# A change to a kernel

A Trainium2 kernel in raw Bass. Each change is traced through the code before it is run; then its result is given, and at the end why.

## The inputs

From the reference program:

~~~python
D_MODEL = 1024
BATCH = 1
SEQ = 512
DEPTH = 2
DEC_BATCH = 8
DEC_SEQ = 8
PAST_LEN = 4096
PAGE_SIZE = 128
D_FF = 2816
EPS = 1e-6
CHUNK = 128
A_GROUPS = 4
A_WIDTH = 512
A_GW = A_WIDTH // A_GROUPS
POOL_WINDOWS = (2, 4, 8, 16)
B_GROUPS = 4
B_WIDTH = 512
B_GW = B_WIDTH // B_GROUPS
POOL_BUF = 15
C_HEADS = 4
C_DQK = 128
C_DV = 256
C_QK_WIDTH = C_HEADS * C_DQK
C_V_WIDTH = C_HEADS * C_DV
MLSTM_CHUNK = 128
N_BRANCH = 3
IN_SPLITS = (A_WIDTH, A_WIDTH, B_WIDTH, C_QK_WIDTH, C_QK_WIDTH, C_V_WIDTH, C_V_WIDTH, C_HEADS, C_HEADS, N_BRANCH * D_MODEL)
IN_COLS = 7688
kernel_name = 'hybrid_gmlp_pool_mlstm_decoder_step'
_drawn_inputs = setup_inputs
def setup_inputs(seed: int = 0) -> dict:
    key = jax.random.key(seed)
    keys = jax.random.split(key, 32)
    ks = [keys[i] for i in range(32)]
    def nrm(shape, scale):
        return jax.random.normal(ks.pop(), shape, jnp.float32) * scale
    def gain(shape):
        return 1.0 + nrm(shape, 0.05)
    inp = {}
    inp['x_prompt'] = nrm((BATCH, SEQ, D_MODEL), 1.0)
    inp['x_sample'] = nrm((DEC_BATCH, DEC_SEQ, D_MODEL), 1.0)
    inp['state_pool'] = nrm((DEPTH, DEC_BATCH, POOL_BUF, B_WIDTH), 1.0)
    inp['state_mlstm_C'] = nrm((DEPTH, DEC_BATCH, C_HEADS, C_DV, C_DQK), 0.1)
    inp['state_mlstm_n'] = nrm((DEPTH, DEC_BATCH, C_HEADS, C_DQK), 0.3)
    inp['state_mlstm_m'] = nrm((DEPTH, DEC_BATCH, C_HEADS), 0.5)
    inp['ffn1_norm_pre'] = gain((DEPTH, D_MODEL))
    inp['ffn1_w_in'] = nrm((DEPTH, D_MODEL, 2 * D_FF), D_MODEL ** -0.5)
    inp['ffn1_w_down'] = nrm((DEPTH, D_FF, D_MODEL), D_FF ** -0.5)
    inp['ffn1_norm_post'] = gain((DEPTH, D_MODEL))
    inp['mix_norm_pre'] = gain((DEPTH, D_MODEL))
    inp['w_in'] = nrm((DEPTH, D_MODEL, IN_COLS), D_MODEL ** -0.5)
    inp['gmlp_ln_g'] = gain((DEPTH, A_WIDTH))
    inp['gmlp_ln_b'] = nrm((DEPTH, A_WIDTH), 0.02)
    inp['gmlp_w_s'] = nrm((DEPTH, A_GROUPS, CHUNK, CHUNK), CHUNK ** -0.5)
    inp['gmlp_b_s'] = 1.0 + nrm((DEPTH, A_GROUPS, CHUNK), 0.1)
    inp['pool_w'] = nrm((DEPTH, B_GROUPS, B_GW, B_GW), B_GW ** -0.5)
    inp['pool_scale'] = gain((DEPTH, B_WIDTH))
    inp['mlstm_i_bias'] = nrm((DEPTH, C_HEADS), 0.1)
    inp['mlstm_f_bias'] = 3.0 + nrm((DEPTH, C_HEADS), 0.5)
    inp['mlstm_norm_g'] = gain((DEPTH, C_V_WIDTH))
    inp['proj_a'] = nrm((DEPTH, A_WIDTH, D_MODEL), A_WIDTH ** -0.5)
    inp['proj_b'] = nrm((DEPTH, B_WIDTH, D_MODEL), B_WIDTH ** -0.5)
    inp['proj_c'] = nrm((DEPTH, C_V_WIDTH, D_MODEL), C_V_WIDTH ** -0.5)
    inp['w_out'] = nrm((DEPTH, D_MODEL, D_MODEL), D_MODEL ** -0.5)
    inp['mix_norm_post'] = gain((DEPTH, D_MODEL))
    inp['ffn2_norm_pre'] = gain((DEPTH, D_MODEL))
    inp['ffn2_w_in'] = nrm((DEPTH, D_MODEL, 2 * D_FF), D_MODEL ** -0.5)
    inp['ffn2_w_down'] = nrm((DEPTH, D_FF, D_MODEL), D_FF ** -0.5)
    inp['ffn2_norm_post'] = gain((DEPTH, D_MODEL))
    return inp
def setup_inputs(seed=0):
    import zlib
    import numpy as np
    out = dict(_drawn_inputs(seed))
    spreads = {}
    factors = {'gmlp_ln_b': 2.896}
    for name, (base, spread) in spreads.items():
        noise = np.random.default_rng([zlib.crc32(name.encode()), seed]).standard_normal(out[name].shape)
        drawn = base * np.exp(spread * noise) if base else spread * noise
        out[name] = jnp.asarray(drawn.astype(out[name].dtype))
    for name, factor in factors.items():
        out[name] = (out[name] * factor).astype(out[name].dtype)
    return out
~~~

## The kernel

This version passes the check below. Parts that the changes do not touch are left out, as marked.

~~~python
from contextlib import ExitStack
import concourse.bass as bass
from concourse import mybir
ALU = mybir.AluOpType
ACT = mybir.ActivationFunctionType
AX = mybir.AxisListType
F32 = mybir.dt.float32
F32R = mybir.dt.float32r
I32 = mybir.dt.int32
P = 128
EPS = 1e-6
NEG = -1e30
POOL_WINDOWS = (2, 4, 8, 16)
def trunk_program(nc, a, o):
    DEPTH, D, TWO_FF = a["ffn1_w_in"].shape
    SEQ = a["x_prompt"].shape[1]
    DB, DS = a["x_sample"].shape[0:2]
    NS = DB * DS
    T = SEQ + NS
    H = T // 2
    DF = TWO_FF // 2
    KD = D // P
    FT = DF // P
    AT = a["gmlp_ln_g"].shape[1] // P
    BT = a["pool_scale"].shape[1] // P
    HEADS, DV, DK = a["state_mlstm_C"].shape[2:5]
    CT_ = HEADS * DV // P
    VH = DV // P
    BUF = a["state_pool"].shape[2]
    NC = SEQ // P
# ... lines 31 to 33 left out
    Z_U, Z_V, Z_B, Z_Q, Z_K, Z_VAL, Z_O = 0, 4, 8, 12, 16, 20, 28
    NZ = 36
    COL_I, COL_F, COL_G = NZ * P, NZ * P + HEADS, NZ * P + 2 * HEADS
    Z_RUNS = [(Z_Q, 16), (Z_V, 4), (Z_U, 4), (Z_B, 4), (Z_O, 8)]
    Z_ORDER = [t0 + i for t0, n in Z_RUNS for i in range(n)]
    HEAD_START = 16
    CHUNK_O = 5
    CHUNK_END = NZ - (8 - CHUNK_O)
    CHUNKS = [min(8, FT - c) for c in range(0, FT, 8)]
    NCH = len(CHUNKS)
    Q_FFN1 = 0
    Q_DOWN1 = Q_FFN1 + FT
    Q_MIX = Q_DOWN1 + KD * NCH // 2
    Q_GATE = Q_MIX + 1 + NZ // 2
# ... lines 48 to 50 left out
    SLOT_USES = Q_DOWN2 + KD * NCH // 2
    PAIRS = 2 * FT + 3 * KD
    G_FFN = (0, FT + 3 * KD)
    G_MIX = FT
    DVE_STEPS = 125
    with ExitStack() as ctx:
# ... lines 57 to 60 left out
        def place(name, shape, dt, at):
            size = 4
            for s in shape[1:]:
                size *= s
            assert base <= at and at + size <= top, (name, at, size, top)
            return nc.alloc_sbuf_tensor_at(name, shape, dt, offset=at)
        TB = 4 * T
# ... lines 68 to 70 left out
        R_AT = RING_AT + 3 * 2 * KD * P * 4
        TAIL_AT = R_AT + NZ * TB
        R_END = R_AT + 2 * 22 * TB
        C_AT = R_END
# ... lines 75 to 85 left out
        a_hi = place("a_hi", [P, AT, T], F32R, R_AT + Z_V * TB)
        a_lo = place("a_lo", [P, AT, T], F32R, TAIL_AT)
        b_hi = place("b_hi", [P, BT, T], F32R, TAIL_AT + AT * TB)
        b_lo = place("b_lo", [P, BT, T], F32R, R_AT + Z_U * TB)
        c_hi = place("c_hi", [P, CT_, T], F32R, R_AT + Z_Q * TB)
        c_lo = place("c_lo", [P, CT_, T], F32R, R_AT + Z_VAL * TB)
        merged_hi = place("merged_hi", [P, KD, T], F32R, R_AT + Z_O * TB)
# ... lines 93 to 97 left out
        cursor = [C_AT]
        def small(name, shape, dt=F32):
            n = 4
            for s in shape[1:]:
                n *= s
            t = place(name, shape, dt, cursor[0])
            cursor[0] += (n + 31) // 32 * 32
            return t
# ... lines 106 to 114 left out
        NGAIN = 6 * KD + BT + CT_
        gains = small("gains", [P, DEPTH * NGAIN])
        gain = small("gain", [P, NGAIN])
# ... lines 118 to 121 left out
        G_POOL, G_HEAD = 6 * KD, 6 * KD + BT
        TMP = cursor[0]
        gate_act = [place(f"gate_act{i}", [P, T], F32, TMP + i * TB) for i in range(2)]
        prod = [place(f"prod{i}", [P, T], F32, TMP + (2 + i) * TB) for i in range(2)]
        sq = [place(f"sq{i}", [P, T], F32, TMP + (4 + i) * TB) for i in range(2)]
# ... lines 127 to 130 left out
        cursor[0] = TMP
# ... lines 132 to 160 left out
        cursor[0] = R_AT + (Z_O + CHUNK_O) * TB
# ... lines 162 to 166 left out
        assert cursor[0] <= TAIL_AT
        cursor[0] = (TAIL_AT + (2 * DB * DK + DB * VE) * 4 + 31) // 32 * 32
        s_vt = small("s_vt", [NS, VE])
        s_kw = small("s_kw", [NS, DK])
        s_den = small("s_den", [NS, 1])
        s_rec = small("s_rec", [NS, 1])
# ... lines 173 to 179 stand in the diff
        ws_s = small("ws_s", [NS, AT, NS])
# ... lines 181 to 188 stand in the diff
        seg = small("seg", [P, WID])
        win_a = small("win_a", [P, WID])
        win_b = small("win_b", [P, WID])
        prev_raw = small("prev_raw", [DB * BUF, BT * P])
# ... lines 193 to 199 stand in the diff
        def halves(t2):
            return t2.rearrange("p (b n) -> p b n", b=2)
        raw = [sem("raw0"), sem("raw1")]
        hi = [sem("hi0"), sem("hi1")]
        lo = [sem("lo0"), sem("lo1")]
        mm = [sem("mm0"), sem("mm1")]
# ... lines 206 to 217 left out
        merge1 = sem("merge1")
# ... lines 219 to 228 left out
        gated = sem("gated")
# ... lines 230 to 236 left out
        z_out = sem("z_out")
# ... lines 238 to 288 left out
        c0_done = [sem("c0_done0"), sem("c0_done1")]
# ... lines 290 to 293 left out
        wsT_s = sem("wsT_s")
# ... lines 295 to 299 left out
        ln_std = sem("ln_std")
        vn_sb = sem("vn_sb")
        vn_done = sem("vn_done")
        mix_ps = sem("mix_ps")
        a_sb = sem("a_sb")
        prev_in = sem("prev_in")
        pw_in = sem("pw_in")
        prev_ps = sem("prev_ps")
        prev_sb = sem("prev_sb")
        prow_ps = sem("prow_ps")
        prow_sb = sem("prow_sb")
        prow_done = sem("prow_done")
# ... lines 312 to 314 left out
        pmix_ps = sem("pmix_ps")
        b_sb = sem("b_sb")
        a_hi_s = sem("a_hi_s")
        a_lo_s = sem("a_lo_s")
        b_hi_s = sem("b_hi_s")
        b_lo_s = sem("b_lo_s")
        o_sig = sem("o_sig")
        c_sb = sem("c_sb")
        c_hi_s = sem("c_hi_s")
        c_lo_s = sem("c_lo_s")
        sig_s = sem("sig_s")
        merged_s = sem("merged_s")
        merged_hi_s = sem("merged_hi_s")
# ... lines 328 to 331 left out
        def cols(w, l, k0, kt, c0_, n=P):
            return w[bass.ds(l, 1), k0 * P:(k0 + kt) * P, bass.ds(c0_, n)].rearrange("a (k p) n -> p (a k) n", p=P)
# ... lines 334 to 336 left out
        def apart(eng):
            eng.sem_inc(passed, 1)
# ... lines 339 to 341 left out
        def _(sp):
            def load(j, q, kt, src, n=P):
                sp.wait_ge(lo[j], q + 1)
                sp.dma_start(w_raw[:, j, 0:kt, 0:n], src).then_inc(raw[j], 16)
# ... lines 346 to 354 left out
            with sp.Fori(0, DEPTH) as l:
                q0 = l * SLOT_USES
                ffn(l, a["ffn1_w_in"], a["ffn1_w_down"], q0 + Q_FFN1)
                load(0, q0 + Q_MIX, KD, cols(a["w_in"], l, 0, KD, COL_I, HEADS), HEADS)
                load(1, q0 + Q_MIX, KD, cols(a["w_in"], l, 0, KD, COL_F, HEADS), HEADS)
                n0_ = 0
                for t0, cnt in Z_RUNS:
                    with sp.Fori(0, cnt // 2) as i:
                        for j in range(2):
                            load(j, q0 + Q_MIX + 1 + n0_ // 2 + i, KD,
# ... lines 365 to 372 stand in the diff
                    for j in range(2):
                        load(j, q0 + Q_OUT + i, KD, cols(a["w_out"], l, 0, KD, i * 2 * P + j * P))
                ffn(l, a["ffn2_w_in"], a["ffn2_w_down"], q0 + Q_FFN2)
        @block.gpsimd
        def _(pool):
# ... lines 378 to 385 left out
            pool.memset(w_hi[:, 0, :, :].bitcast(F32), 0.0).then_inc(mm[0], 1)
            pool.memset(w_hi[:, 1, :, :].bitcast(F32), 0.0).then_inc(mm[1], 1)
# ... lines 388 to 396 left out
            pool.affine_select(out=block01[:, :], in_=block01[:, :], compare_op=ALU.is_ge, fill=0.0, base=0,
                               pattern=[[-DS, DB]], channel_multiplier=1).then_inc(s_const, 1)
            pool.affine_select(out=last01[:, :], in_=last01[:, :], compare_op=ALU.not_equal, fill=1.0,
                               base=1 - DS, pattern=[[-DS, DB]], channel_multiplier=1).then_inc(s_const, 1)
            pool.wait_ge(s_const, 13)
            m3 = mask_s[:, :].rearrange("p (b t) -> p b t", b=DB)
            pool.affine_select(out=m3, in_=m3, compare_op=ALU.is_ge, fill=NEG, base=0,
                               pattern=[[-DS, DB], [0, DS]], channel_multiplier=1).then_inc(s_const, 1)
            pool.affine_select(out=block01[:, :], in_=block01[:, :], compare_op=ALU.is_ge, fill=0.0, base=DS - 1,
                               pattern=[[DS, DB]], channel_multiplier=-1).then_inc(s_const, 1)
            def lo_part(j, q, kt, n=P):
                pool.wait_ge(hi[j], q + 1)
                pool.tensor_tensor(w_lo[:, j, 0:kt, 0:n], w_raw[:, j, 0:kt, 0:n],
                                   w_hi[:, j, 0:kt, 0:n].bitcast(F32), ALU.subtract).then_inc(lo[j], 1)
            def ffn(q0):
# ... lines 412 to 414 left out
                with pool.Fori(0, KD // 2) as i:
                    for n in range(2 * NCH):
                        lo_part(n % 2, q0 + FT + i * NCH + n // 2, CHUNKS[n % NCH])
            with pool.Fori(0, DEPTH) as l:
                q0 = l * SLOT_USES
                ffn(q0 + Q_FFN1)
                lo_part(0, q0 + Q_MIX, KD, HEADS)
                lo_part(1, q0 + Q_MIX, KD, HEADS)
                with pool.Fori(0, NZ // 2) as i:
# ... lines 424 to 432 stand in the diff
                ffn(q0 + Q_FFN2)
        @block.tensor
        def _(pe):
            def transpose(out, in_, n):
                return pe.transpose(out, in_, ident[0:n, 0:n])
            def unit(j, q, kt, n_ps, rhs_hi, rhs_lo, k0=0, first=True, last=True):
                pe.wait_ge(lo[j], q + 2)
                for k in range(kt):
                    for part, (w, r) in enumerate(((w_hi, rhs_hi), (w_hi, rhs_lo), (w_lo, rhs_hi))):
                        for b in range(2):
                            ins = pe.matmul(ps[:, 2 * n_ps + b, 0:H], w[:, j, k, :],
                                            r(k0 + k)[:, b * H:(b + 1) * H],
                                            start=first and k == 0 and part == 0,
                                            stop=last and k == kt - 1 and part == 2)
                ins.then_inc(mm[j], 1)
            def first_units(l, s, q, n_ps):
                for j in range(2):
                    pe.wait_ge(lo[j], q + 2)
                for k in range(KD):
                    pe.wait_ge(h_lo_s, (l * 3 + s) * KD + k + 1)
                    for j in range(2):
# ... lines 454 to 457 left out
                        if k == KD - 1:
                            ins.then_inc(mm[j], 1)
            hh = lambda k: h_hi[:, k, :]
            hl = lambda k: h_lo[:, k, :]
# ... lines 462 to 466 left out
            def pre_norm(l, s):
                nb = l * 3 + s
                for k in range(KD):
                    pe.wait_ge(x_sq, nb * KD + k + 1)
                    sum_rows(3, sq[k % 2][:, :], k == 0, k == KD - 1).then_inc(x_ss, 1)
# ... lines 472 to 511 left out
            with pe.Fori(0, DEPTH) as l:
# ... lines 513 to 518 left out
                def z_tile(n, i=0, pair_=None, left=1):
                    pe.wait_ge(z_out, l * NZ + n + 2 * i + 2 - left)
                    unit(n % 2, q0 + Q_MIX + 1 + n // 2 + i, KD, n % 2 if pair_ is None else pair_, hh, hl)
# ... lines 522 to 531 left out
                for ch in range(NC + 1):
                    t0, n = tokens(ch)
# ... lines 534 to 547 left out
                zn = HEAD_START
                n = P
                for ch in range(NC):
                    h = ch
                    t0 = ch * P
                    cc = l * NC + ch
# ... lines 554 to 643 left out
                    pe.wait_ge(cu_sb, hs * VH + 1)
                    c0_update(1)
                    pe.wait_ge(st_sb, l * NC + ch + 1)
                    pe.wait_ge(hc_sb, cc + 1)
# ... lines 648 to 652 left out
                    pe.wait_ge(cu_sb, (hs + 1) * VH)
# ... lines 654 to 661 left out
                for i in range(HEADS * VH):
                    h, vh = i // VH, i % VH
# ... lines 664 to 671 left out
                for ch in range(NC + 1):
                    t0, n = tokens(ch)
# ... lines 674 to 676 left out
                    for g in range(AT):
                        ins = transpose(ps[0:n, bk, g * P:(g + 1) * P], z[:, Z_V + g, t0:t0 + n], P)
                    ins.then_inc(av_ps, 1)
                pe.wait_ge(wsT_s, l + 1)
                pe.matmul(ps[0:NS, 6, 0:AT * DS], rep8[:, :], wsT[0:DS, :, 0:DS], start=True, stop=True)\
                    .then_inc(wss_ps, 1)
# ... lines 683 to 689 stand in the diff
                    pe.wait_ge(vn_sb, cc + 1)
                    if ch >= 2:
                        pe.wait_ge(a_sb, cc - 1)
                    for g in range(AT):
                        out = ps[:, bk, g * n:(g + 1) * n]
                        if ch < NC:
                            bias, weights = bs_row[0:1, g, :], wsT[:, g, :]
                        else:
                            bias, weights = bs_row[0:1, g:g + 1, 0:DS].broadcast_to([1, DB, DS]), ws_s[:, g, :]
                            out_b = out.rearrange("p (b t) -> p b t", b=DB)
                        pe.matmul(out if ch < NC else out_b, ones[0:1, :], bias, start=g == 0, stop=False,
                                  skip_group_check=True)
# ... lines 702 to 739 stand in the diff
                apart(pe)
                out_tiles(l, 1, q0 + Q_OUT, [KD], lambda k: merged_hi[:, k, :],
                          lambda k: (merged_lo0 if k < KD // 2 else merged_lo1)[:, k % (KD // 2), :])
                post_norm(l, 1)
                pre_norm(l, 2)
# ... lines 745 to 747 left out
            for ch in range(NC + 1):
                t0, n = tokens(ch)
# ... lines 750 to 756 left out
        def _(act):
# ... lines 758 to 765 left out
            def pre_norm(l, s):
                nb = l * 3 + s
                for k in range(KD):
# ... lines 769 to 771 left out
                    act.activation(sq[k % 2][:, :], xT[:, k, :], ACT.Square).then_inc(x_sq, 1)
                root(2 * nb)
                for k in range(KD):
                    act.wait_ge(h_f, nb * KD + k + 1)
                    act.activation(h_hi[:, k, :], prod[k % 2][:, :], ACT.Copy).then_inc(h_hi_s, 1)
            def hi_part(j, q):
                act.wait_ge(raw[j], (q + 1) * 16)
                act.wait_ge(mm[j], q + 1)
                act.activation(w_hi[:, j, :, :], w_raw[:, j, :, :], ACT.Copy).then_inc(hi[j], 1)
# ... lines 781 to 813 left out
            for ch in range(NC + 1):
                t0, n = tokens(ch)
# ... lines 816 to 828 left out
            for ch in range(NC + 1):
                t0, n = tokens(ch)
# ... lines 831 to 839 left out
            with act.Fori(0, DEPTH) as l:
                link = Link(l)
# ... lines 842 to 848 left out
                lsl = bass.ds(l, 1)
# ... lines 850 to 859 left out
                def z_tile(n, t, i=0, pair_=None):
                    hi_part(n % 2, q0 + Q_MIX + 1 + n // 2 + i + 1)
                    dst = z[:, bass.ds(t + 2 * i, 1), :].rearrange("p a (b n) -> p (a b) n", b=2)
                    act.activation(dst, pair(n % 2 if pair_ is None else pair_), ACT.Copy).then_inc(z_out, 1)
# ... lines 864 to 887 left out
                zn = HEAD_START
                for ch in range(NC):
                    h = ch
                    t0, n = ch * P, P
                    cc = l * NC + ch
# ... lines 893 to 940 left out
                    def store_c0(vh):
                        act.wait_ge(cu_sb, hs * VH + vh + 1)
                        dst = o["C_sample"][lsl, :, h, vh * P:(vh + 1) * P, :]
                        act.dma_start(dst.rearrange("a b v k -> v (a b) k"), c0[:, vh, :, :]).then_inc(c0_done[vh], 16)
# ... lines 945 to 948 left out
                    act.wait_ge(hct_ps, cc + 1)
# ... lines 950 to 954 left out
                    act.activation(z[:, Z_VAL + VH * h:Z_VAL + VH * (h + 1), SEQ:T],
                                   ps[:, 2, 0:VH * NS].rearrange("p (c n) -> p c n", c=VH), ACT.Copy).then_inc(s_ht_sb, 1)
                    if h < HEADS - 1:
                        act.wait_ge(c0_done[0], 16 * (hs + 1))
# ... lines 959 to 962 left out
                act.activation(nT_out[:, :], ps[0:HEADS, 6, 0:P], ACT.Copy).then_inc(cT_sb, 1)
# ... lines 964 to 966 left out
                act.dma_start(o["n_prompt"][lsl, 0].rearrange("a h k -> (a h) k"), nT_out[:, :]).then_inc(c_done, 16)
                act.dma_start(o["n_sample"][lsl].rearrange("a b h k -> (a b) (h k)"), n0[:, :]).then_inc(n_done, 16)
                act.wait_ge(n_done, 16 * (l + 1))
                act.dma_start(ws_raw[:, :, :], a["gmlp_w_s"][lsl].rearrange("a g t s -> t (a g) s")).then_inc(a_in, 16)
                act.dma_start(bs_row[:, :, :], a["gmlp_b_s"][lsl]).then_inc(a_in, 16)
                act.dma_start(ln_gb[:, 0, :], a["gmlp_ln_g"][lsl, :].broadcast_to([P, AT * P])).then_inc(a_in, 16)
                act.dma_start(ln_gb[:, 1, :], a["gmlp_ln_b"][lsl, :].broadcast_to([P, AT * P])).then_inc(a_in, 16)
                act.wait_ge(c_done, 32 * (l + 1))
                act.dma_start(prev_raw[:, :], a["state_pool"][lsl].rearrange("a b r c -> (a b r) c")).then_inc(prev_in, 16)
                act.dma_start(o["pool_sample"][lsl, :, 0:BUF - DS, :], a["state_pool"][lsl, :, DS:BUF, :]).then_inc(prow_done, 16)
                for ch in range(NC + 1):
                    t0, n = tokens(ch)
                    bk = (4, 5, 4, 5, 7)[ch]
                    act.wait_ge(av_ps, l * (NC + 1) + ch + 1)
# ... lines 981 to 1004 stand in the diff
                    act.activation(seg[:, BUF:BUF + SEQ], z[:, Z_B + g, 0:SEQ], ACT.Copy)
                    ss = seg[:, BUF + SEQ:WID].rearrange("p (b r) -> p b r", b=DB)
# ... lines 1007 to 1029 stand in the diff
                            act.activation(merged_hi[:, bass.ds(2 * i + m2, 1), :].rearrange("p a n -> p (a n)"),
                                           sq[m2][:, :], ACT.Copy).then_inc(merged_hi_s, 1)
                out_tiles(l, 1, q0 + Q_OUT, 1)
                root(2 * (l * 3 + 1) + 1)
                pre_norm(l, 2)
                ffn(l, 1, q0 + Q_FFN2)
                root(2 * (l * 3 + 2) + 1)
            for ch in range(NC + 1):
                t0, n = tokens(ch)
                act.wait_ge(xo_ps, ch + 1)
                act.activation(x_in[0:n, ch, 0:512], ps[0:n, 2 * (ch % 3), :], ACT.Copy)
                act.activation(x_in[0:n, ch, 512:1024], ps[0:n, 2 * (ch % 3) + 1, :], ACT.Copy).then_inc(xo_sb, 1)
                act.wait_ge(xo_sb, ch + 1)
                dst = o["y_prompt"][0, t0:t0 + n, :] if ch < NC else o["y_sample"].rearrange("b t d -> (b t) d")
                act.dma_start(dst, x_in[0:n, ch, :]).then_inc(xo_done, 16)
# ... lines 1045 to 1048 left out
            act.wait_ge(vn_done, 16 * DEPTH)
            act.wait_ge(prow_done, 48 * DEPTH)
            for vh in range(VH):
                act.wait_ge(c0_done[vh], 16 * HEADS * DEPTH)
        @block.vector
        def _(dve):
# ... lines 1055 to 1063 left out
            def recip_root(n_ps, ri):
                dve.tensor_scalar(halves(rstd[:, :]), pair(n_ps), 1.0 / D, EPS, ALU.mult, ALU.add).then_inc(rs_var, 1)
                dve.wait_ge(rs_sqrt, ri + 1)
                dve.reciprocal(rstd[:, :], rstd[:, :]).then_inc(rs_inv, 1)
# ... lines 1068 to 1129 left out
            with dve.Fori(0, DEPTH) as l:
                link = Link(l)
# ... lines 1132 to 1210 left out
                for ch in range(NC):
                    h = ch
                    t0, n = ch * P, P
                    cc = l * NC + ch
                    hs = l * HEADS + h
                    inter, w_in = tok_exp[:, ch, 0:HEADS], tok_exp[:, ch, 64:64 + HEADS]
# ... lines 1217 to 1239 left out
                    dve.wait_ge(qk_ps, cc + 1)
                    dve.wait_ge(dt_sb, cc + 1)
                    dve.scalar_tensor_tensor(out=wt[:, :, :], in0=ps[:, 4, :].rearrange("p (h t) -> p h t", h=HEADS),
                                             scalar=QK_SCALE, in1=dt_[:, :, :], op0=ALU.mult, op1=ALU.mult).then_inc(wt_sb, 1)
                    link(c0_decay(1))
                    def two_heads(r):
# ... lines 1246 to 1249 left out
                        dve.tensor_tensor(num[:, hr, :], num[:, hr, :], ps[:, 4:6, 0:VE], ALU.add).then_inc(num_sb, 1)
# ... lines 1251 to 1256 left out
                    dve.tensor_tensor(s_num[:, :], s_num[:, :], ps[0:NS, 2, 0:VE], ALU.add).then_inc(s_num_sb, 1)
# ... lines 1258 to 1264 left out
                    def c0_add(vh):
                        dve.wait_ge(cu_ps, hs * VH + vh + 1)
                        cv = c0[:, vh, :, :]
                        dve.tensor_tensor(cv, cv, ps[:, 2:4, :].rearrange("p b (c k) -> p (b c) k", k=DK),
                                          ALU.add).then_inc(cu_sb, 1)
                    c0_add(0)
                    dve.wait_ge(st_ps, l * NC + ch + 1)
                    link(dve.tensor_tensor(state[:, :, :], state[:, :, :],
                                           decay[:, :, ch:ch + 1].broadcast_to([P, HEADS, VE]), ALU.mult))
# ... lines 1274 to 1280 stand in the diff
                                         op0=ALU.is_ge, op1=ALU.mult).then_inc(wsT_s, 1)
                dve.wait_ge(wss_ps, l + 1)
                for g in range(AT):
                    rep = ps[0:NS, 6, g * DS:(g + 1) * DS].unsqueeze(1).broadcast_to([NS, DB, DS])
                    dve.scalar_tensor_tensor(out=ws_s[:, g, :].rearrange("p (b t) -> p b t", b=DB),
                                             in0=mask_s[:, :].rearrange("p (b t) -> p b t", b=DB), scalar=-0.5, in1=rep,
                                             op0=ALU.is_ge, op1=ALU.mult)
                for ch in range(NC + 1):
                    _, n = tokens(ch)
                    dve.wait_ge(av_sb, l * (NC + 1) + ch + 1)
                    link(dve.bn_stats(ln_stats[0:n, ch, :], vn[0:n, ch, :]), True)
# ... lines 1292 to 1317 stand in the diff
                    for j in range(g + 1):
                        dst = bufs[j % 2]
                        first += step
                        link(dve.tensor_tensor(dst[:, first:WID], src[:, first:WID], src[:, first - step:WID - step], ALU.add))
                        src, step = dst, 2 * step
                    if g:
                        dve.wait_ge(pmix_ps, gg)
                    dve.scalar_tensor_tensor(out=pooled[:, 16:SEQ], in0=src[:, BUF + 16:BUF + SEQ], scalar=1.0 / w,
                                             in1=seg[:, BUF + 16:BUF + SEQ], op0=ALU.mult, op1=ALU.subtract)
                    sview = lambda t_: t_[:, BUF + SEQ:WID].rearrange("p (b r) -> p b r", b=DB)[:, :, BUF:BUF + DS]
                    dve.scalar_tensor_tensor(out=pooled[:, SEQ:T].rearrange("p (b t) -> p b t", b=DB), in0=sview(src),
                                             scalar=1.0 / w, in1=sview(seg), op0=ALU.mult, op1=ALU.subtract)
# ... lines 1330 to 1375 stand in the diff
                out_tiles(l, 1)
                post_norm(l, 1)
                pre_norm(l, 2)
                ffn(l, 1)
                post_norm(l, 2)
                assert link.n == DVE_STEPS, link.n
# ... lines 1382 to 1407 left out
~~~

## The check

Each version is built for the chip and then run in the instruction-level simulator with its race detector on. The run must end, and the outputs must be finite and agree with the reference within bounds. A version can fail by a data race, a semaphore race, a deadlock, NaN or inf, wrong values, a read of memory that it has not written, or a refusal by the build. The simulator fills memory that was never written with NaN and refuses most reads of bytes that still belong to an earlier tile.

## Change 1, to the kernel above

~~~diff
--- before.py
+++ after.py
@@ -173,7 +173,7 @@
         s_ss = small("s_ss", [NS, 1])
         s_var = small("s_var", [NS, 1])
         assert cursor[0] <= R_END
-        cursor[0] = TMP
+        cursor[0] = TMP + 2 * TB
         ln_gb = small("ln_gb", [P, 2, AT * P])
         ws_raw = small("ws_raw", [P, AT, P])
         wsT = small("wsT", [P, AT, P])
@@ -181,8 +181,8 @@
         bs_row = small("bs_row", [1, AT, P])
         vn = small("vn", [P, NC + 1, AT * P])
         ln_stats = small("ln_stats", [P, NC + 1, 6])
-        ln_mv = small("ln_mv", [P, NC + 1, 2])
-        ln_rstd = small("ln_rstd", [P, NC + 1])
+        ln_mvr = small("ln_mvr", [P, 3 * (NC + 1)])
+        ln_mv, ln_rstd = ln_mvr[:, 0:2 * (NC + 1)].rearrange("p (c v) -> p c v", v=2), ln_mvr[:, 2 * (NC + 1):]
         pool_rows_p = small("pool_rows_p", [BUF, BT * P])
         WID = BUF + SEQ + DB * (BUF + DS)
         cursor[0] = TAIL_AT
@@ -193,7 +193,7 @@
         prevT = small("prevT", [P, BT, DB * BUF])
         pooled = small("pooled", [P, T])
         pool_rows_s = small("pool_rows_s", [NS, BT * P])
-        pool_w = place("pool_w_sb", [P, BT, P], F32, TMP + 4096)
+        pool_w = place("pool_w_sb", [P, BT, P], F32, TMP + 2 * TB + 4096)
         ps = ctx.enter_context(nc.psum_tensor("ps", [P, 8, 512], F32))
         def pair(n):
             return ps[:, 2 * n:2 * n + 2, 0:H]
@@ -365,8 +365,11 @@
                                  cols(a["w_in"], l, 0, KD, (t0 + j) * P + i * 2 * P))
                     n0_ += cnt
                 with sp.Fori(0, KD) as m:
-                    for br, (w, kt) in enumerate((("proj_a", AT), ("proj_b", BT), ("proj_c", CT_))):
-                        q = q0 + Q_GATE + 3 * m + br
+                    load(0, q0 + Q_GATE + m, KD, cols(a["w_in"], l, 0, KD, COL_G + 2 * D + m * P))
+                    load(1, q0 + Q_GATE + m, CT_, cols(a["proj_c"], l, 0, CT_, m * P))
+                with sp.Fori(0, KD) as m:
+                    for br, (w, kt) in enumerate((("proj_a", AT), ("proj_b", BT))):
+                        q = q0 + Q_GATE + KD + 2 * m + br
                         load(0, q, KD, cols(a["w_in"], l, 0, KD, COL_G + br * D + m * P))
                         load(1, q, kt, cols(a[w], l, 0, kt, m * P))
                 with sp.Fori(0, KD // 2) as i:
@@ -424,9 +427,12 @@
                     for j in range(2):
                         lo_part(j, q0 + Q_MIX + 1 + i, KD)
                 with pool.Fori(0, KD) as m:
-                    for br, kt in enumerate((AT, BT, CT_)):
-                        lo_part(0, q0 + Q_GATE + 3 * m + br, KD)
-                        lo_part(1, q0 + Q_GATE + 3 * m + br, kt)
+                    lo_part(0, q0 + Q_GATE + m, KD)
+                    lo_part(1, q0 + Q_GATE + m, CT_)
+                with pool.Fori(0, KD) as m:
+                    for br, kt in enumerate((AT, BT)):
+                        lo_part(0, q0 + Q_GATE + KD + 2 * m + br, KD)
+                        lo_part(1, q0 + Q_GATE + KD + 2 * m + br, kt)
                 with pool.Fori(0, KD // 2) as i:
                     for j in range(2):
                         lo_part(j, q0 + Q_OUT + i, KD)
@@ -683,7 +689,7 @@
                 while zn < NZ:
                     z_tile(zn)
                     zn += 1
-                for ch in range(NC + 1):
+                def mix_a(ch):
                     t0, n = tokens(ch)
                     cc = l * (NC + 1) + ch
                     bk = 4 + ch % 2
@@ -702,38 +708,61 @@
                         ins = pe.matmul(out, vn[0:n, ch, g * P:(g + 1) * P], weights, start=False,
                                         stop=g == AT - 1, skip_group_check=True)
                     ins.then_inc(mix_ps, 1)
-                pe.wait_ge(prev_in, 16 * (l + 1))
-                apart(pe)
-                NPREV = DB * BUF
-                pe.wait_ge(z_out, l * NZ + NZ + 2)
-                for g in range(BT):
-                    transpose(ps[:, 6, g * NPREV:(g + 1) * NPREV], prev_raw[:, g * P:(g + 1) * P], NPREV)
-                for g in range(BT):
-                    transpose(ps[0:BUF, 7, g * P:(g + 1) * P], z[:, Z_B + g, SEQ - BUF:SEQ], P)
-                for g in range(BT):
-                    ins = transpose(ps[0:NS, 0, g * P:(g + 1) * P], z[:, Z_B + g, SEQ:T], P)
-                ins.then_inc(prow_ps, 1)
-                pe.wait_ge(pw_in, 16 * (l + 1))
-                pe.wait_ge(prow_sb, l + 1)
-                for g in range(BT):
+                def rows_b():
+                    pe.wait_ge(prev_in, 16 * (l + 1))
+                    pe.wait_ge(a_sb, l * (NC + 1) + NC)
+                    apart(pe)
+                    NPREV = DB * BUF
+                    for g in range(BT):
+                        transpose(ps[:, 6, g * NPREV:(g + 1) * NPREV], prev_raw[:, g * P:(g + 1) * P], NPREV)
+                    for g in range(BT):
+                        transpose(ps[0:BUF, 7, g * P:(g + 1) * P], z[:, Z_B + g, SEQ - BUF:SEQ], P)
+                    for g in range(BT):
+                        ins = transpose(ps[0:NS, 5, g * P:(g + 1) * P], z[:, Z_B + g, SEQ:T], P)
+                    ins.then_inc(prow_ps, 1)
+                def mix_b(g):
                     gg = l * BT + g
+                    if g == 0:
+                        pe.wait_ge(pw_in, 16 * (l + 1))
+                        pe.wait_ge(prow_sb, l + 1)
+                    else:
+                        pe.wait_ge(b_sb, gg)
                     pe.wait_ge(pooled_s, gg + 1)
                     for b in range(2):
                         ins = pe.matmul(ps[:, 6 + b, 0:H], pool_w[:, g, :], pooled[:, b * H:(b + 1) * H],
                                         start=True, stop=True)
                     ins.then_inc(pmix_ps, 1)
-                    pe.wait_ge(b_sb, gg + 1)
+                between = {(0, 0): lambda: (mix_a(0), mix_a(1)), (0, 1): lambda: (mix_a(2), mix_a(3)),
+                           (1, 0): lambda: (mix_a(4), rows_b())}
+                for g in range(BT):
+                    between[(2 + g, 0)] = lambda g=g: mix_b(g)
+                for m in range(KD):
+                    q = q0 + Q_GATE + m
+                    if m == 0:
+                        pe.wait_ge(z_out, l * NZ + NZ + 2)
+                    else:
+                        pe.wait_ge(sig_s, l * 3 * KD + m)
+                    unit(0, q, KD, 1, hh, hl)
+                    if (m, 0) in between:
+                        between[(m, 0)]()
+                    if m == 0:
+                        pe.wait_ge(c_lo_s, (l + 1) * CT_)
+                    else:
+                        pe.wait_ge(gated, l * PAIRS + G_MIX + m + 2)
+                    unit(1, q, CT_, 0, lambda k: c_hi[:, k, :], lambda k: c_lo[:, k, :])
+                    if (m, 1) in between:
+                        between[(m, 1)]()
                 pe.wait_ge(a_lo_s, l + 1)
                 pe.wait_ge(b_lo_s, l + 1)
-                pe.wait_ge(c_lo_s, (l + 1) * CT_)
+                pe.wait_ge(gated, l * PAIRS + G_MIX + KD + 2)
                 apart(pe)
-                branches = ((a_hi, a_lo, AT), (b_hi, b_lo, BT), (c_hi, c_lo, CT_))
+                branches = ((a_hi, a_lo, AT), (b_hi, b_lo, BT))
                 with pe.Fori(0, KD // 2) as i:
                     for m2 in range(2):
                         for br, (bh, bl, kt) in enumerate(branches):
-                            n = 3 * m2 + br
-                            pe.wait_ge(gated, l * PAIRS + G_MIX + 6 * i + n + 1)
-                            q = q0 + Q_GATE + 6 * i + n
+                            n = 2 * m2 + br
+                            pe.wait_ge(gated, l * PAIRS + G_MIX + KD + 4 * i + n + 1)
+                            q = q0 + Q_GATE + KD + 4 * i + n
                             unit(0, q, KD, 2 * (n % 2), hh, hl)
                             unit(1, q, kt, 2 * (n % 2) + 1, lambda k: bh[:, k, :], lambda k: bl[:, k, :])
                 pe.wait_ge(merged_lo_s, (l + 1) * KD)
@@ -981,24 +1010,35 @@
                     act.activation(vn[0:n, ch, :], ps[0:n, bk, :], ACT.Gelu_apprx_tanh).then_inc(av_sb, 1)
                 act.activation(z[:, Z_U:Z_U + AT, :], z[:, Z_U:Z_U + AT, :], ACT.Gelu_apprx_tanh).then_inc(u_gelu, 1)
                 act.wait_ge(ln_var, l + 1)
-                act.activation(ln_rstd[:, :], ln_rstd[:, :], ACT.Sqrt).then_inc(ln_std, 1)
+                act.activation(ln_rstd, ln_rstd, ACT.Sqrt).then_inc(ln_std, 1)
+                def sigmoid_o(t0, t1):
+                    act.activation(z[:, Z_O + t0:Z_O + t1, :], z[:, Z_O + t0:Z_O + t1, :], ACT.Sigmoid).then_inc(o_sig, 1)
+                def c_hi_parts(t0, t1):
+                    for t in range(t0, t1):
+                        act.wait_ge(c_sb, l * CT_ + t + 1)
+                        act.activation(c_hi[:, t, :], z[:, Z_O + t, :], ACT.Copy).then_inc(c_hi_s, 1)
+                sigmoid_o(0, CHUNK_O)
+                z_tile(zn, Z_ORDER[zn])
+                zn += 1
+                c_hi_parts(0, CHUNK_O)
+                act.wait_ge(wsT_s, l + 1)
+                act.dma_start(pool_w[:, :, :], a["pool_w"][lsl].rearrange("a g c d -> c (a g) d")).then_inc(pw_in, 16)
                 while zn < NZ:
                     z_tile(zn, Z_ORDER[zn])
                     zn += 1
-                act.wait_ge(vn_sb, (l + 1) * (NC + 1))
-                act.dma_start(o["gmlp_v_sample"][lsl].rearrange("a b t c -> (a b t) c"), vn[0:NS, NC, :]).then_inc(vn_done, 16)
-                act.wait_ge(wsT_s, l + 1)
-                act.dma_start(pool_w[:, :, :], a["pool_w"][lsl].rearrange("a g c d -> c (a g) d")).then_inc(pw_in, 16)
+                sigmoid_o(CHUNK_O, CT_)
+                c_hi_parts(CHUNK_O, CT_)
                 NPREV = DB * BUF
-                act.wait_ge(prow_ps, l + 1)
-                act.activation(prevT[:, :, :], ps[:, 6, 0:BT * NPREV].rearrange("p (g r) -> p g r", g=BT), ACT.Copy)
-                act.activation(pool_rows_p[:, :], ps[0:BUF, 7, :], ACT.Copy)
-                act.activation(pool_rows_s[:, :], ps[0:NS, 0, :], ACT.Copy).then_inc(prow_sb, 1)
-                act.wait_ge(prow_sb, l + 1)
-                act.dma_start(o["pool_prompt"][lsl, 0].rearrange("a r c -> (a r) c"), pool_rows_p[:, :]).then_inc(prow_done, 16)
-                act.dma_start(o["pool_sample"][lsl, :, BUF - DS:BUF, :], pool_rows_s[:, :]).then_inc(prow_done, 16)
-                act.activation(z[:, Z_O:Z_O + CT_, :], z[:, Z_O:Z_O + CT_, :], ACT.Sigmoid).then_inc(o_sig, 1)
-                for g in range(BT):
+                def rows_b():
+                    act.wait_ge(prow_ps, l + 1)
+                    act.activation(prevT[:, :, :], ps[:, 6, 0:BT * NPREV].rearrange("p (g r) -> p g r", g=BT), ACT.Copy)
+                    act.activation(pool_rows_p[:, :], ps[0:BUF, 7, :], ACT.Copy)
+                    act.activation(pool_rows_s[:, :], ps[0:NS, 5, :], ACT.Copy).then_inc(prow_sb, 1)
+                    act.wait_ge(prow_sb, l + 1)
+                    act.dma_start(o["pool_prompt"][lsl, 0].rearrange("a r c -> (a r) c"), pool_rows_p[:, :]).then_inc(prow_done, 16)
+                    act.dma_start(o["pool_sample"][lsl, :, BUF - DS:BUF, :], pool_rows_s[:, :]).then_inc(prow_done, 16)
+                    act.dma_start(o["gmlp_v_sample"][lsl].rearrange("a b t c -> (a b t) c"), vn[0:NS, NC, :]).then_inc(vn_done, 16)
+                def seg_b(g):
                     gg = l * BT + g
                     if g:
                         act.wait_ge(pooled_s, gg)
@@ -1007,23 +1047,30 @@
                     act.activation(ss[:, :, 0:BUF], prevT[:, g, :].rearrange("p (b r) -> p b r", b=DB), ACT.Copy)
                     act.activation(ss[:, :, BUF:BUF + DS], z[:, Z_B + g, SEQ:T].rearrange("p (b t) -> p b t", b=DB),
                                    ACT.Copy).then_inc(seg_sb, 1)
-                act.wait_ge(a_sb, (l + 1) * (NC + 1))
-                act.activation(a_hi[:, :, :], z[:, Z_U:Z_U + AT, :], ACT.Copy).then_inc(a_hi_s, 1)
-                act.wait_ge(b_sb, (l + 1) * BT)
-                act.wait_ge(prow_done, 48 * (l + 1))
-                act.activation(b_hi[:, :, :], z[:, Z_B:Z_B + BT, :], ACT.Copy).then_inc(b_hi_s, 1)
-                for t in range(CT_):
-                    act.wait_ge(c_sb, l * CT_ + t + 1)
-                    act.activation(c_hi[:, t, :], z[:, Z_O + t, :], ACT.Copy).then_inc(c_hi_s, 1)
+                for m in range(KD):
+                    hi_part(0, q0 + Q_GATE + m + 1)
+                    act.wait_ge(gated, l * PAIRS + G_MIX + m + 1)
+                    act.activation(halves(gate_act[m % 2][:, :]), pair(1), ACT.Sigmoid).then_inc(sig_s, 1)
+                    if m == 1:
+                        rows_b()
+                    if 1 <= m <= BT:
+                        seg_b(m - 1)
+                    if m == KD - 2:
+                        act.wait_ge(a_sb, (l + 1) * (NC + 1))
+                        act.activation(a_hi[:, :, :], z[:, Z_U:Z_U + AT, :], ACT.Copy).then_inc(a_hi_s, 1)
+                        act.wait_ge(b_sb, (l + 1) * BT)
+                        act.wait_ge(prow_done, 48 * (l + 1))
+                        act.activation(b_hi[:, :, :], z[:, Z_B:Z_B + BT, :], ACT.Copy).then_inc(b_hi_s, 1)
+                    hi_part(1, q0 + Q_GATE + m + 1)
                 act.wait_ge(vn_done, 16 * (l + 1))
                 for half in range(2):
                     with act.Fori(2 * half, 2 * half + 2) as i:
                         for m2 in range(2):
-                            for br in range(3):
-                                n = 3 * m2 + br
+                            for br in range(2):
+                                n = 2 * m2 + br
                                 for j in range(2):
-                                    hi_part(j, q0 + Q_GATE + 6 * i + n + 1)
-                                act.wait_ge(gated, l * PAIRS + G_MIX + 6 * i + n + 1)
+                                    hi_part(j, q0 + Q_GATE + KD + 4 * i + n + 1)
+                                act.wait_ge(gated, l * PAIRS + G_MIX + KD + 4 * i + n + 1)
                                 act.activation(halves(gate_act[n % 2][:, :]), pair(2 * (n % 2)), ACT.Sigmoid)\
                                     .then_inc(sig_s, 1)
                             act.wait_ge(merged_s, l * KD + 2 * i + m2 + 1)
@@ -1274,7 +1321,7 @@
                     dve.tensor_tensor(state[:, :, :], state[:, :, :], ps[:, 4:8, 0:VE], ALU.add).then_inc(st_sb, 1)
                     c0_add(1)
                 dve.wait_ge(ws_ps, l + 1)
-                dve.memset(ln_rstd[:, :], 1.0)
+                dve.memset(ln_rstd, 1.0)
                 m3 = mask_p[:, :].unsqueeze(1).broadcast_to([P, AT, P])
                 dve.scalar_tensor_tensor(out=wsT[:, :, :], in0=m3, scalar=-0.5,
                                          in1=ps[:, 6, :].rearrange("p (g t) -> p g t", g=AT),
@@ -1292,26 +1339,37 @@
                     link(dve.bn_aggr(ln_mv[0:n, ch, :], ln_stats[0:n, ch, :]))
                     ins = dve.tensor_scalar(ln_rstd[0:n, ch:ch + 1], ln_mv[0:n, ch, 1:2], EPS, None, ALU.add)
                 ins.then_inc(ln_var, 1)
+                def branch_c(t0, t1):
+                    for t in range(t0, t1 + 1):
+                        if t < t1:
+                            g = G_HEAD + t
+                            dve.scalar_tensor_tensor(out=z[:, Z_O + t, :], in0=z[:, Z_VAL + t, :], scalar=gain[:, g:g + 1],
+                                                     in1=z[:, Z_O + t, :], op0=ALU.mult, op1=ALU.mult).then_inc(c_sb, 1)
+                        if t > t0:
+                            dve.wait_ge(c_hi_s, l * CT_ + t)
+                            dve.tensor_tensor(c_lo[:, t - 1, :], z[:, Z_O + t - 1, :], c_hi[:, t - 1, :].bitcast(F32),
+                                              ALU.subtract).then_inc(c_lo_s, 1)
+                dve.wait_ge(o_sig, 2 * l + 1)
+                branch_c(0, CHUNK_O)
                 dve.wait_ge(ln_std, l + 1)
-                link(dve.reciprocal(ln_rstd[:, :], ln_rstd[:, :]))
+                link(dve.reciprocal(ln_rstd, ln_rstd))
                 for ch in range(NC + 1):
                     _, n = tokens(ch)
                     v_ = vn[0:n, ch, :]
                     link(dve.tensor_scalar(v_, v_, ln_mv[0:n, ch, 0:1], ln_rstd[0:n, ch:ch + 1], ALU.subtract, ALU.mult))
                     link(dve.tensor_tensor(v_, v_, ln_gb[0:n, 0, :], ALU.mult))
                     dve.tensor_tensor(v_, v_, ln_gb[0:n, 1, :], ALU.add).then_inc(vn_sb, 1)
+                dve.wait_ge(o_sig, 2 * l + 2)
+                branch_c(CHUNK_O, CT_)
                 dve.wait_ge(u_gelu, l + 1)
-                for ch in range(NC + 1):
+                def gate_a(ch):
                     t0, n = tokens(ch)
-                    cc = l * (NC + 1) + ch
-                    dve.wait_ge(mix_ps, cc + 1)
+                    dve.wait_ge(mix_ps, l * (NC + 1) + ch + 1)
                     dst = z[:, Z_U:Z_U + AT, t0:t0 + n]
                     dve.tensor_tensor(dst, dst, ps[:, 4 + ch % 2, 0:AT * n].rearrange("p (g t) -> p g t", g=AT),
                                       ALU.mult).then_inc(a_sb, 1)
-                for vh in range(VH):
-                    dve.wait_ge(c0_done[vh], 16 * HEADS * (l + 1))
-                link(dve.memset(seg[:, 0:BUF], 0.0))
-                for g, w in enumerate(POOL_WINDOWS):
+                def pool_b(g):
+                    w = POOL_WINDOWS[g]
                     gg = l * BT + g
                     dve.wait_ge(seg_sb, gg + 1)
                     src, step, first, bufs = seg, 1, 0, (win_a, win_b)
@@ -1330,46 +1388,58 @@
                     link(dve.tensor_tensor(pooled[:, 0:16], src[:, BUF:BUF + 16], recip16[:, g, :], ALU.mult))
                     ins = dve.tensor_tensor(pooled[:, 0:16], pooled[:, 0:16], seg[:, BUF:BUF + 16], ALU.subtract)
                     ins.then_inc(pooled_s, 1)
-                    dve.wait_ge(pmix_ps, gg + 1)
+                def scale_b(g):
+                    dve.wait_ge(pmix_ps, l * BT + g + 1)
                     dve.tensor_scalar(halves(z[:, Z_B + g, :]), pair(3), gain[:, G_POOL + g:G_POOL + g + 1], None,
                                       ALU.mult).then_inc(b_sb, 1)
-                dve.wait_ge(a_hi_s, l + 1)
-                dve.tensor_tensor(a_lo[:, :, :], z[:, Z_U:Z_U + AT, :], a_hi[:, :, :].bitcast(F32), ALU.subtract).then_inc(a_lo_s, 1)
-                dve.wait_ge(a_lo_s, l + 1)
-                dve.wait_ge(b_hi_s, l + 1)
-                dve.tensor_tensor(b_lo[:, :, :], z[:, Z_B:Z_B + BT, :], b_hi[:, :, :].bitcast(F32), ALU.subtract).then_inc(b_lo_s, 1)
-                dve.wait_ge(o_sig, l + 1)
-                for t in range(CT_ + 1):
-                    if t < CT_:
-                        g = G_HEAD + t
-                        dve.scalar_tensor_tensor(out=z[:, Z_O + t, :], in0=z[:, Z_VAL + t, :], scalar=gain[:, g:g + 1],
-                                                 in1=z[:, Z_O + t, :], op0=ALU.mult, op1=ALU.mult).then_inc(c_sb, 1)
-                    if t:
-                        dve.wait_ge(c_hi_s, l * CT_ + t)
-                        dve.tensor_tensor(c_lo[:, t - 1, :], z[:, Z_O + t - 1, :], c_hi[:, t - 1, :].bitcast(F32),
-                                          ALU.subtract).then_inc(c_lo_s, 1)
+                gate_a(0)
+                gate_a(1)
+                for m in range(KD):
+                    if m == 1:
+                        gate_a(4)
+                        for vh in range(VH):
+                            dve.wait_ge(c0_done[vh], 16 * HEADS * (l + 1))
+                        link(dve.memset(seg[:, 0:BUF], 0.0))
+                        pool_b(0)
+                    if 2 <= m < 2 + BT:
+                        scale_b(m - 2)
+                        if m < 1 + BT:
+                            pool_b(m - 1)
+                    dve.wait_ge(sig_s, l * 3 * KD + m + 1)
+                    dve.wait_ge(mm[1], l * SLOT_USES + Q_GATE + m + 2)
+                    dve.tensor_tensor(halves(z[:, Z_O + m, :]), halves(gate_act[m % 2][:, :]), pair(0), ALU.mult)\
+                        .then_inc(gated, 1)
+                    if m == 0:
+                        gate_a(2)
+                        gate_a(3)
+                    if m == KD - 2:
+                        dve.wait_ge(a_hi_s, l + 1)
+                        dve.tensor_tensor(a_lo[:, :, :], z[:, Z_U:Z_U + AT, :], a_hi[:, :, :].bitcast(F32), ALU.subtract)\
+                            .then_inc(a_lo_s, 1)
+                        dve.wait_ge(a_lo_s, l + 1)
+                        dve.wait_ge(b_hi_s, l + 1)
+                        dve.tensor_tensor(b_lo[:, :, :], z[:, Z_B:Z_B + BT, :], b_hi[:, :, :].bitcast(F32), ALU.subtract)\
+                            .then_inc(b_lo_s, 1)
                 for half, m_lo in enumerate((merged_lo0, merged_lo1)):
                     apart(dve)
                     with dve.Fori(0, 2) as i:
                         for m2 in range(2):
-                            m = 4 * half + m2
-                            for br in range(3):
-                                n = 3 * m2 + br
-                                dve.wait_ge(sig_s, l * 3 * KD + 12 * half + 6 * i + n + 1)
-                                if br == 0:
-                                    dst = sq[m2]
-                                else:
-                                    dst = prod[n % 2]
+                            m = 4 * half + 2 * i + m2
+                            for br in range(2):
+                                n = 2 * m2 + br
+                                dve.wait_ge(sig_s, l * 3 * KD + KD + 8 * half + 4 * i + n + 1)
+                                dst = prod[m2] if br else sq[m2]
                                 dve.tensor_tensor(halves(dst[:, :]), halves(gate_act[n % 2][:, :]), pair(2 * (n % 2) + 1),
                                                   ALU.mult).then_inc(gated, 1)
-                                dve.wait_ge(gated, l * PAIRS + G_MIX + 12 * half + 6 * i + n + 3)
-                                if br == 1:
-                                    dve.tensor_tensor(sq[m2][:, :], sq[m2][:, :], prod[n % 2][:, :], ALU.add).then_inc(merge1, 1)
-                                if br == 2:
-                                    dve.wait_ge(merge1, l * KD + 4 * half + 2 * i + m2 + 1)
-                                    dve.tensor_tensor(sq[m2][:, :], sq[m2][:, :], prod[n % 2][:, :], ALU.add).then_inc(merged_s, 1)
-                            dve.wait_ge(merged_hi_s, l * KD + 4 * half + 2 * i + m2 + 1)
-                            hi_t = merged_hi[:, bass.ds(4 * half + 2 * i + m2, 1), :].bitcast(F32)
+                                dve.wait_ge(gated, l * PAIRS + G_MIX + KD + 8 * half + 4 * i + n + 3)
+                                if br == 0:
+                                    c_m = z[:, bass.ds(Z_O + m, 1), :].rearrange("p a n -> p (a n)")
+                                    dve.tensor_tensor(sq[m2][:, :], sq[m2][:, :], c_m, ALU.add).then_inc(merge1, 1)
+                                else:
+                                    dve.wait_ge(merge1, l * KD + m + 1)
+                                    dve.tensor_tensor(sq[m2][:, :], sq[m2][:, :], prod[m2][:, :], ALU.add).then_inc(merged_s, 1)
+                            dve.wait_ge(merged_hi_s, l * KD + m + 1)
+                            hi_t = merged_hi[:, bass.ds(m, 1), :].bitcast(F32)
                             dve.tensor_tensor(m_lo[:, bass.ds(2 * i + m2, 1), :].rearrange("p a n -> p (a n)"),
                                               sq[m2][:, :], hi_t.rearrange("p a n -> p (a n)"), ALU.subtract)\
                                 .then_inc(merged_lo_s, 1)
~~~

### Trace

1. Hunks in order.
   - Layout: the A-branch scratch moves from `TMP` to `TMP + 2 * TB`; `ln_mv` and `ln_rstd` become views of `ln_mvr`; `pool_w` follows.
   - SP and Pool: the gate slots are reordered to 8 C pairs, then 16 A/B pairs.
   - PE: `mix_a`, `rows_b` and `mix_b` are interleaved with a C loop (banks 0-3); the sample rows go to bank 5; the A/B loop uses `KD + 4i + n`.
   - ACT: the sigmoid of O and the c_hi copies come early in two chunks; `rows_b`, `seg_b`, a_hi and b_hi sit in the C loop.
   - DVE: `branch_c`, `gate_a`, `pool_b` and `scale_b` are interleaved; the C product goes to `z[Z_O+m]` and is added in the A/B loop.

2. Layout bytes. TB = 2304. New offsets from TMP: ln_gb 4608, ws_raw 8704, wsT 10752, ws_s 12800, bs_row 13824, vn 15872-26112, ln_stats 128 bytes, ln_mvr 64 bytes (60 padded), pool_rows_p to 28352. pool_w at 4608+4096 = 8704 is exactly ws_raw, 2048 bytes each, and its DMA still follows `wait_ge(wsT_s, l + 1)`. gate_act takes 0-4608, so C sigmoids touch no A scratch. The top of SBUF and the start of TMP are in left-out lines; the end of this scratch moves by 4608-32 = 4576 bytes, and the total cannot be formed.

3. Do the moved DMA targets hit an in-flight source? ln_gb, ws_raw and bs_row are issued before `wait_ge(c_done, ...)`. The offset of nT_out and of the head scratch is in left-out lines 132-160. The printed lines do not decide it, so this stays a residual risk.

4. Slot counts. Q_GATE = Q_MIX+19. ACT tile 34 prefetches j=0 for Q_MIX+1+17+1 = Q_GATE, and tile 35 does it for j=1. C trip m prefetches Q_GATE+m+1; trip 7 gives Q_GATE+8 = Q_GATE+KD. A/B first trip gives KD+1, the last (i=3, n=3) KD+16 = 24, which is Q_OUT. SP and Pool use Q_GATE+m and Q_GATE+KD+2m+br, 0..23. All agree, with proj_c at kt=8 and the gate column at 2D.

5. C handshakes. `gated` carries a base of 2, as its old waits show. ACT at m waits m+1, so products up to m-2 are done: gate_act[m%2] is free. PE unit 0 writes pair 1 after `sig_s` >= m, the previous sigmoid. PE unit 1 writes pair 0 after m+2, meaning m products. DVE waits sig_s m+1 and mm[1] Q_GATE+m+2; mm starts at 1, so that is unit Q_GATE+m complete. At m=0 PE waits z_out NZ+2, which frees both pairs from tiles 34 and 35. Trips 0, 4 and 7 hold alike.

6. Does the early branch C read unready data? `sigmoid_o(0,5)` covers tiles 28-32; tiles 33-35 come from z_tile 33..35 and get the second sigmoid. o_sig is 2l+1 and 2l+2, and DVE waits on those. branch_c writes z[Z_O+t], ACT waits c_sb before copying c_hi, and DVE waits c_hi_s before c_lo. c_hi overlays Q and K: ACT is past `av_ps`, which PE issues after the heads. MATMULs complete in program order by the Trainium skill's TensorE page, so those reads ended. c_lo[t-1] overlays VAL t-1, already used for c_sb t-1, which c_hi_s implies complete.

7. Deadlock around the early part? ACT passes sigmoid_o, z_tile 33 (PE needs only weights and z_out), then c_hi needing c_sb from DVE, which has given ln_var and needs only o_sig 1. DVE then normalises on ln_std, already given. It waits for o_sig 2, which needs tiles 34 and 35. PE produces these before any mix wait. Second c_hi chunk likewise. The chain moves.

8. Interleave m=0. PE: unit 0, mix_a(0), mix_a(1), unit 1, mix_a(2) waiting a_sb 1, mix_a(3) waiting a_sb 2. DVE: gate_a(0), gate_a(1), product 0, gate_a(2), gate_a(3). No circle.
   - m=1: PE unit 0, mix_a(4) waits a_sb 3, rows_b waits a_sb 4 (ch 3, the bank 5 user, read). Only then does it write bank 5. Channel 4 remains in bank 4, which DVE reads while ACT reads 5, 6, 7: different banks, so the PSUM page's collision rule is met. ACT: sigmoid 1, rows_b, seg_b(0). DVE: gate_a(4), pool_b(0), product 1. PE unit 1 needs only product 0.

9. m=2..5. PE mix_b(g) at m=g+2 waits pooled_s g+1, given by DVE pool_b(g) at m=g+1. DVE scale_b(g) at m=g+2 waits pmix g+1; mix_b(g+1) waits b_sb g+1 before rewriting banks 6 and 7. ACT seg_b(1) at m=2 waits pooled_s 1 before overwriting seg, and pool_b waits pmix before overwriting pooled. The last is seg_b(3) at m=4, mix_b(3) at m=5. Could mix_b(0) write banks 6/7 while ACT reads rows? `prow_sb` closes it.

10. The removed vn_sb wait before the gmlp_v_sample DMA: it now follows prow_ps, whose PE instruction follows mix_a(4), which waited the fifth vn_sb. Closed by that chain. vn_done is still waited before A/B, and prow_done 48 before b_hi.

11. Tail overlays. seg 0, win_a 2848, win_b 5696, prev_raw 8544, prevT 10592, pooled 12512, pool_rows_s 14816-16864. a_lo takes 0-9216, b_hi 9216-18432. At m=6 ACT has waited b_sb 4 and prow_done before b_hi; a_lo on DVE waits a_hi_s, after the last seg_b, and follows scale_b(3) on its queue. b_lo overlays U after a_lo_s. Seg against the c0 store: seg_b's place relative to prow_ps is unaltered and DVE keeps its c0_done waits.

12. A/B loop. PE first waits gated KD+2 = all eight C products, so pairs 0 and 1 are free; n=1 uses pairs 2 and 3 (banks 4-7), freed by a_sb, prow_sb (bank 5) and b_sb, implied by a_lo_s and b_lo_s. All three branches are summed once.

13. Views and builder counts. ln_mv is [P,5,2] and ln_rstd [P,5] within 15 columns; memset and sqrt take those APs. `link` calls are neither added nor lost: memset, reciprocal, bn and pool steps remain, so 125 should stand. GpSimd still touches SBUF only. PE's `apart` still runs once in rows_b and once before A/B.

14. No fault is established. The riskiest new access is bank 5 for the sample rows, closed by `pe.wait_ge(a_sb, l * (NC + 1) + NC)`. What remains is the hidden layout: the scratch's end moved by 4576 bytes and the moved DMA targets before c_done. The forecast is a pass.

Verdict before the run: it passes the check (chance of passing: 80 in 100).

### Result

The version failed with a data race.

~~~text
RaceCondition: Single-core race (core 0)
READ(z_59) without proper synchronization with prior op WRITE(z_59) which is Activation instruction #425, but this READ is only synchronized with Activation instructions through #420.
Prior Instruction I-6911 : ACT Activation out=[dt.float32@z_59_set+19584:[[20736, 128], [1, 576]]] in=[dt.float32@ps_set:[[4096, 128], [512, 2], [1, 288]], 0, 1, 0] func=ActivationFunctionType.Copy  update:S[z_out]++1
Current Instruction I-6916 : ACT Activation out=[dt.float32@z_59_set+19008:[[20736, 128], [1, 1728]]] in=[dt.float32@z_59_set+19008:[[20736, 128], [1, 1728]], 0, 1, 0] func=ActivationFunctionType.Sigmoid  update:S[o_sig]++1
~~~

## Trying a fix

The write, I-6911 (ACT #425), starts at z element 19584 = 34 * 576: it is `z_tile` copying tile 34. The read, I-6916, starts at 19008 = 33 * 576 and spans 1728 elements, tiles 33 to 35: it is the added `sigmoid_o(CHUNK_O, CT_)`, ordered only behind ACT #420. PE's unit for tile 35 waits `z_out` at `l * NZ + 36`, which with two base counts covers tiles up to 33, so its completion says nothing of the copies of 34 and 35. Formerly the whole sigmoid followed `prow_ps`, behind PE's wait for `l * NZ + NZ + 2`; the change lost that chain. ACT must wait for that full count before the second sigmoid. The first chunk stays behind `av_ps`, and `seg_b` behind `prow_ps`, so one wait suffices.

~~~diff
--- before.py
+++ after.py
@@ -1027,4 +1027,5 @@
                     z_tile(zn, Z_ORDER[zn])
                     zn += 1
+                act.wait_ge(z_out, l * NZ + NZ + 2)
                 sigmoid_o(CHUNK_O, CT_)
                 c_hi_parts(CHUNK_O, CT_)
~~~

The count `l * NZ + NZ + 2` is reached only when tiles 34 and 35 have both landed, and the next increments come from ACT itself in the next layer, so no semaphore race follows. ACT waits on work it has already issued, so no circle arises; space and the `link` count stay the same. The risk is a second fault in the C loop or the A/B loop, which the stopped run likely never reached; their printed handshakes look sound. Chance of passing: 82 in 100.

The patched version passed the check.

The pass confirms that the `z_out` wait is enough; the patched version was not run on a chip. It is a real completion wait and cures the fault, giving up any overlap between the last tile copies and the second sigmoid. The cause's "The first chunk stays behind `av_ps`" guesses at left-out lines; the printed chain is `av_sb`, raised by later ACT instructions, then DVE's `ln_var`, on which ACT waits. The two base counts of `z_out` also come from left-out lines; the pass bears them out, since with fewer the wait would not end and with more it would not cover tile 35.

## Why change 1 failed

For the checker, issue order on ACT is not completion. Before the change, PE's full `z_out` wait, carried to ACT by `prow_ps`, protected the sigmoid. The rule comes from the message; the Trainium skill's VectorE page measures same-engine stale reads when nothing intervenes. Tile 34 has the tile 35 copy behind it, but tile 35 directly precedes the sigmoid, 1152 elements into it. Chip harm is not settled (not run).

The trace in hindsight. Step 6 went wrong. It wrote "tiles 33-35 come from z_tile 33..35 and get the second sigmoid" and then checked only that DVE waits on `o_sig`. It took ACT's issue order as completion order between the copies and the sigmoid.

The printed lines showed the gap: `z_tile` on ACT ends in `.then_inc(z_out, 1)`, and no wait for the last counts stands between it and `sigmoid_o(CHUNK_O, CT_)`. Step 5 quoted the `z_out` wait of NZ + 2, but on PE, where it orders nothing for ACT before the sigmoid. Listing what the `prow_ps` wait, now moved below the sigmoid, had carried for it would have exposed this. Step 14 was wrong with step 6: the hidden layout was not all that remained, and the forecast of a pass failed.

To carry over. When an instruction is moved ahead of a cross-engine wait, check that some remaining wait on that engine reaches the completion of each tile it reads, and that a wait or an explicit drain does so for tiles the same engine wrote just before.
